# Two-layer trunk of state-space, differential-attention and gated feed-forward blocks

A Trainium2 kernel in Tile, and a series of changes to it. Each change is traced through the code, then its result is given.

For each of two layers the kernel normalises 1024 token rows, projects them, runs a state-space branch and a four-head differential attention branch, merges both, and applies a gated feed-forward block. Many float32 operands are split into two F32R parts, and most feed-forward products use a seven-product block scheme fed by two software rings, `W` for weights and `A7` for the gate results that pass through the DRAM tiles `gd`. TensorE accumulates in PSUM tiles of the `mm`, `sm` and `bg` pools, while VectorE and ScalarE evacuate these and, with GpSimd, prepare SBUF tiles, most of them from the 40 slots of tag `s4`. Background generators in `bg` advance at most one step per `bg.tick()`, and a store handed to `store` is issued by `flush` at the start of the following tick. Semaphores are generated from the order in which the code names reads and writes, so a load depends on a store only when the store stands earlier in that order.

## The inputs

The reference program's inputs, by name, type and shape:

~~~text
x: float32 [1, 1024, 1024]
positions: int32 [1, 1024]
norm_mix: float32 [2, 1024]
w_in: float32 [2, 1024, 2048]
ssm_lambda_re: float32 [2, 32, 64]
ssm_lambda_im: float32 [2, 32, 64]
ssm_log_step: float32 [2, 32]
ssm_b_re: float32 [2, 32, 64, 16]
ssm_b_im: float32 [2, 32, 64, 16]
ssm_c_re: float32 [2, 32, 16, 64]
ssm_c_im: float32 [2, 32, 16, 64]
ssm_d: float32 [2, 32, 16]
ssm_w_glu: float32 [2, 512, 1024]
ssm_norm: float32 [2, 512]
lambda_q1: float32 [2, 64]
lambda_k1: float32 [2, 64]
lambda_q2: float32 [2, 64]
lambda_k2: float32 [2, 64]
attn_subln: float32 [2, 128]
w_out: float32 [2, 1024, 1024]
norm_ffn: float32 [2, 1024]
w_up: float32 [2, 1024, 5632]
w_conv: float32 [2, 3, 5632]
b_conv: float32 [2, 5632]
w_down: float32 [2, 2816, 1024]
norm_final: float32 [1024]
~~~

## The kernel

This version passes the check below. Parts that the changes do not touch are left out, as marked.

~~~python
import math
from contextlib import ExitStack
import concourse.bass as bass
import concourse.tile as tile
from concourse import mybir
from concourse.masks import make_identity
from concourse._compat import with_exitstack
F32 = mybir.dt.float32
F32R = mybir.dt.float32r
BF16 = mybir.dt.bfloat16
I32 = mybir.dt.int32
AF = mybir.ActivationFunctionType
ALU = mybir.AluOpType
AX = mybir.AxisListType
MAGIC = 12582912.0
TWO_PI = 2.0 * math.pi
PARTS = [6.0, 0.25, 0.03125, 0.001953125]
PARTS.append(TWO_PI - sum(PARTS))
LN2_HI = 0.693359375
LN2_LO = math.log(2.0) - LN2_HI
RSQRT_SEED = float(0x5F3759DF + 0x40000000 - 0x00400000)
DEPTH = 2
D = 1024
T = 1024
SSM = 512
NG = 32
NH = 4
FFN = 2816
NF = FFN // 128
EPS = 1e-6
ROT_HALF = 8
ROPE_THETA = 500000.0
DENSE = [("hv", 0), ("h", 1), ("u", 0), ("u", 1), ("h", 2), ("v", 1), ("h", 3)]
INV_FREQ = [1.0, 0.1939227432012558, 0.03760603070259094, 0.007292664609849453, 0.0014142135623842478, 0.00027424818836152554, 5.3182957344688475e-05, 1.0313385246263351e-05]
LG = 11
SY = 8
MASK = -(2.0 ** 100)
NW = 9
PAIRS = [3, 3, 3]
NPAIR = sum(PAIRS)
TAIL = list(range(2 * NPAIR, NF))
UP_ORDER = ["11", "12", "s2", "s1", "s3", "22", "s4"]
DN_ORDER = ["11", "12", "s2", "s3", "s1", "22", "s4"]
PARTNER = {"11": "11", "12": "21", "s4": "22", "22": "t4", "s1": "t1", "s2": "t2", "s3": "t3"}
@with_exitstack
def trunk_kernel(ctx: ExitStack, tc: tile.TileContext, A: dict, out: bass.AP, dbg: dict):
    nc = tc.nc
    V, G, PE, dma = nc.vector, nc.gpsimd, nc.tensor, nc.sync.dma_start
    x_in = A["x"][0]
    P4 = ctx.enter_context(tc.tile_pool(name="p4", bufs=40))
    P4W = ctx.enter_context(tc.tile_pool(name="p4w", bufs=NW))
    PC = ctx.enter_context(tc.tile_pool(name="pc", bufs=1))
    PW = ctx.enter_context(tc.tile_pool(name="pw", bufs=1))
    MM = ctx.enter_context(tc.tile_pool(name="mm", bufs=2, space=bass.MemoryType.PSUM))
    SM = ctx.enter_context(tc.tile_pool(name="sm", bufs=2, space=bass.MemoryType.PSUM))
    BG = ctx.enter_context(tc.tile_pool(name="bg", bufs=2, space=bass.MemoryType.PSUM))
    DR = ctx.enter_context(tc.tile_pool(name="dr", bufs=1, space=bass.MemoryType.DRAM))
    def s4(name):
        return P4.tile([128, 1024], F32, tag="s4", name=name)
    def w4(name):
        return P4W.tile([128, 1024], F32, tag="w4", name=name)
    def mmt(name):
        return MM.tile([128, 1024], F32, tag="mm", name=name)
    def smt(name):
        return SM.tile([128, 512], F32, tag="sm", name=name)
    def bgt(name):
        return BG.tile([128, 512], F32, tag="bg", name=name)
    def tiny(name, n=32):
        assert n <= 32
        return PW.tile([128, 32], F32, tag="tiny", bufs=13, name=name)[:, :n]
    def few(name, n):
        assert n <= 8
        return PW.tile([128, 8], F32, tag="few", bufs=8, name=name)[:, :n]
    def pair(name, n):
        assert n <= 2
        return PW.tile([128, 2], F32, tag="pair", bufs=14, name=name)[:, :n]
    def wk(name, n):
        assert n <= 256
        return PW.tile([128, 256], F32, tag="wk", bufs=2, name=name)[:, :n]
    def act(o, i, f, **kw):
        return nc.scalar.activation(o, i, f, **kw)
    def tt(o, a, b, op):
        V.tensor_tensor(o, a, b, op=op)
    def ts(o, a, s1, s2, op0, op1):
        V.tensor_scalar(o, a, s1, s2, op0, op1)
    def stt(o, a, s, b, op0, op1):
        return V.scalar_tensor_tensor(o, a, s, b, op0, op1)
    MUL, ADD, SUB = ALU.mult, ALU.add, ALU.subtract
    def show(name, src):
        if name in dbg:
            dma(dbg[name], src)
    class Tasks:
        def __init__(self):
            self.q, self.late = [], []
        def store(self, dst, src):
            self.late.append((dst, src))
        def flush(self):
            late, self.late = self.late, []
            for dst, src in late:
                dma(dst, src)
        def add(self, gen):
            e = [gen, 0]
            self.q.append(e)
            return e
        def step(self, e):
            if e[1] > 0:
                e[1] -= 1
                return
            n = next(e[0], self)
            if n is self:
                self.q.remove(e)
            else:
                e[1] = n or 0
        def tick(self):
            self.flush()
            for e in list(self.q):
                self.step(e)
        def finish(self, *es):
            es = es or self.q
            while any(e in self.q for e in es):
                self.tick()
    bg = Tasks()
    store = bg.store
    ident = PC.tile([128, 128], F32, name="ident")
    make_identity(nc, ident)
    cst = PC.tile([128, 4], F32, name="cst")
    sgn, twopi_s, halfpi, nsgn = (cst[:, i:i + 1] for i in range(4))
    for h, v in ((0, 1.0), (1, -1.0)):
        G.memset(cst[64 * h:64 * h + 64, 0:1], v)
        G.memset(cst[64 * h:64 * h + 64, 1:2], -v * TWO_PI)
        G.memset(cst[64 * h:64 * h + 64, 3:4], -v)
    G.memset(cst[:, 2:3], math.pi / 2)
    msk = PC.tile([1, 192], BF16, name="msk")
    G.memset(msk[:, 0:64], MASK)
    G.memset(msk[:, 64:128], 0.0)
    G.memset(msk[:, 128:192], 1.0)
    def pexp(o, x, n):
        t = tiny("pe_t", n)
        xc = tiny("pe_x", n)
        r = tiny("pe_r", n)
        ts(xc, x, -87.0, 88.0, ALU.max, ALU.min)
        ts(t, xc, 1.0 / math.log(2.0), MAGIC + 127.0, MUL, ADD)
        nf = tiny("pe_n", n)
        ts(nf, t, -(MAGIC + 127.0), None, ADD, ALU.bypass)
        stt(r, nf, -LN2_HI, xc, MUL, ADD)
        stt(r, nf, -LN2_LO, r, MUL, ADD)
        q = tiny("pe_q", n)
        ts(q, r, 1.0 / 5040, None, MUL, ALU.bypass)
        for d in (720, 120, 24, 6, 2, 1):
            stt(q, q, 1.0 / d, r, ADD, MUL)
        V.tensor_single_scalar(t.bitcast(I32), t.bitcast(I32), 23, op=ALU.logical_shift_left)
        stt(o, q, 1.0, t, ADD, MUL)
    def red2pi(r, th, n, times):
        src = th
        for _ in range(times):
            k = tiny("rd_k", n)
            ts(k, src, 1.0 / TWO_PI, MAGIC, MUL, ADD)
            ts(k, k, -MAGIC, None, ADD, ALU.bypass)
            for p in PARTS:
                stt(r, k, -p, src, MUL, ADD)
                src = r
        ts(r, r, math.pi, -math.pi, ALU.min, ALU.max)
    def sincos(s, c, r, n):
        a = tiny("sc_a", n)
        act(s, r, AF.Sin)
        act(a, r, AF.Abs)
        act(c, a, AF.Sin, scale=-1.0, bias=halfpi)
# ... lines 168 to 179 left out
            if it < 2:
                stt(y, a, 1.5, y, ADD, MUL)
            else:
                stt(a, a, 0.5, y, ADD, MUL)
                tt(y, y, a, ADD)
    def split(dst, src, eng):
        hi, lo = dst[:, 0:512], dst[:, 512:1024]
        act(hi.bitcast(F32R), src, AF.Copy)
        eng.tensor_tensor(lo.bitcast(F32R), src, hi, op=SUB)
        return hi.bitcast(F32R), lo.bitcast(F32R)
    class Ring:
        def __init__(self, alloc, depth, stages):
            self.alloc, self.depth, self.extra = alloc, depth, stages
            self.loads, self.nload, self.jobs, self.made, self.pos = [], 0, [], [], 0
            self.fences = []
        def load(self, fn):
            self.loads.append([fn, None])
            return len(self.loads) - 1
        def job(self, need, fn):
            self.jobs.append((need, fn))
        def src(self, h):
            return self.loads[h][1]
        def upto(self, n):
            while self.nload < min(n, len(self.loads)):
                e = self.loads[self.nload]
                e[1] = e[0]()
                self.nload += 1
        def pump(self, n):
            while len(self.made) < min([n, len(self.jobs)] + self.fences[:1]):
                need, fn = self.jobs[len(self.made)]
                self.upto(need + 1)
                self.made.append(fn(self.alloc(f"op{len(self.made)}")))
                self.upto(need + 1 + self.extra)
        def take(self, n=1):
            self.pump(self.pos + max(n, self.depth))
            r = self.made[self.pos:self.pos + n]
            self.pos += n
            return r
    class Seven:
        def __init__(self, ring, kind, srcs, need, eng):
            self.ring, self.kind, self.srcs, self.need, self.eng = ring, kind, srcs, need, eng
            self.tmp = None
        def block(self, name):
            h, c = self.srcs[name]
            return self.ring.src(h)[:, c:c + 512]
        def make(self, name, dst):
            k, b = self.kind, self.block
            p = {"11": lambda: b("11"), "12": lambda: b("12"), "21": lambda: b("21"), "22": lambda: b("22")}
            e = self.eng(name)
            if name not in p and self.tmp is None:
                self.tmp = s4("w7")
                x, y = self.tmp[:, 0:512], self.tmp[:, 512:1024]
                f = self.eng("f")
                if k == "s":
                    f.tensor_tensor(x, b("21"), b("22"), op=ADD)
                    f.tensor_tensor(y, x, b("11"), op=SUB)
                else:
                    f.tensor_tensor(x, b("12"), b("11"), op=SUB)
                    f.tensor_tensor(y, b("22"), x, op=SUB)
            if name in p:
                v = p[name]()
            elif name[1] in "12":
                v = self.tmp[:, 0:512] if name[1] == "1" else self.tmp[:, 512:1024]
            elif name == "s3":
                v = b("21")
                e.tensor_tensor(v, b("11"), v, op=SUB)
            elif name == "t3":
                v = b("12")
                e.tensor_tensor(v, b("22"), v, op=SUB)
            elif name == "s4":
                v = b("12")
                e.tensor_tensor(v, v, self.tmp[:, 512:1024], op=SUB)
            else:
                v = b("21")
                e.tensor_tensor(v, self.tmp[:, 512:1024], v, op=SUB)
            return split(dst, v, e)
    W = Ring(w4, NW, 2)
    A7 = Ring(lambda n: s4("a" + n), 6, 2)
    def wcols(w, k0, kn, c0, n):
        return w[k0 * 128:(k0 + kn) * 128, c0:c0 + n].rearrange("(k p) n -> p k n", p=128)
# ... lines 260 to 263 left out
            def load(k=k):
                st = s4("st")
                v = st.rearrange("p (k n) -> p k n", k=m)
                for src, c0 in parts:
                    dma(v[:, :, c0:c0 + src.shape[2]], src[:, k:k + m, :])
                return st
# ... lines 270 to 273 left out
    def take_plain(kn, n):
        per = 512 // n
        r = []
        for hi, lo in W.take(kn // per):
            for q in range(per):
                r.append((hi[:, q * n:q * n + n], lo[:, q * n:q * n + n]))
        return r
    def tile_load(src, name):
        def load():
            st = s4(name)
            dma(st if len(src.shape) == 2 else st.rearrange("p (k n) -> p k n", k=src.shape[1]), src)
            return st
        return load
    for l in range(DEPTH):
# ... lines 288 to 313 left out
        p0 = 0
        for np_ in PAIRS:
            sv = []
            for p in range(p0, p0 + np_):
# ... lines 318 to 326 left out
        for f in TAIL:
            h = W.load(tile_load(A["w_down"][l][128 * f:128 * f + 128, :], "wd"))
            for q in range(2):
                W.job(h, lambda d, h=h, q=q: split(d, W.src(h)[:, 512 * q:512 * q + 512], G))
    def mm3(o, l, r, first, last, go_on=False):
        PE.matmul(o, l[0], r[0], start=first, stop=False, skip_group_check=go_on)
        PE.matmul(o, l[0], r[1], start=False, stop=False, skip_group_check=go_on)
        PE.matmul(o, l[1], r[0], start=False, stop=last, skip_group_check=go_on)
    class Pieces:
        def __init__(self, name, kt, tn):
            self.name, self.kt, self.tn, self.t = name, kt, tn, {}
            assert kt * tn == 1024
        def tile(self, k, c):
            key = (k // self.kt, c // self.tn)
            if key not in self.t:
                self.t[key] = tuple(s4(f"{self.name}{q}") for q in "hl")
            return self.t[key]
        def put(self, k, kn, c, n, src, view=lambda v: v, eng=V):
            hi, lo = (view(t.rearrange("p (k n) -> p k n", k=self.kt)
                           [:, k % self.kt:k % self.kt + kn, c % self.tn:c % self.tn + n])
                      for t in self.tile(k, c))
            act(hi.bitcast(F32R), src, AF.Copy)
            eng.tensor_tensor(lo.bitcast(F32R), src, hi, op=SUB)
        def get(self, k, c, n):
            return tuple(t.bitcast(F32R).rearrange("p (k n) -> p k n", k=self.kt)
                         [:, k % self.kt, c % self.tn:c % self.tn + n] for t in self.tile(k, c))
        def tok(self, k, t):
            return self.get(k, 128 * t, 128)
    def gbc(src, name):
        g = s4(name)
        dma(g, src.partition_broadcast(128))
        return g
    squares, scaled, copies = [], [], []
    def norm_rows(xs, g, os):
        n = len(xs)
        ss, y = few("ss", n), few("rstd", n)
        for i, (x, o) in enumerate(zip(xs, os)):
            squares.append(act(o, x, AF.Square, accum_out=ss[:, i:i + 1]))
        newton(y, ss, n, 1.0 / D, EPS)
        for i, (x, o) in enumerate(zip(xs, os)):
            scaled.append(stt(o, x, y[:, i:i + 1], g, MUL, MUL))
    def turned(hs, k):
        n = 128 * len(hs)
        ps = bgt("nt")
        for q in range(2):
            for i, hn in enumerate(hs):
                PE.transpose(ps[:, q * n + 128 * i:q * n + 128 * i + 128],
                             hn[:, (k + q) * 128:(k + q + 1) * 128], ident)
        return ps[:, :2 * n].rearrange("p (k n) -> p k n", k=2)
    def norm_to(xs, g, H, ts_):
        hs = [s4("hn") for _ in xs]
        norm_rows(xs, g, hs)
        yield 1
        for k in range(0, 8, 2):
            H.put(k, 2, 128 * ts_[0], 128 * len(hs), turned(hs, k))
            if k % 4 == 2:
                yield
    cosr = PC.tile([128, 8, 8], F32, name="cosr")
    sinr = PC.tile([128, 8, 8], F32, name="sinr")
# ... lines 386 to 400 left out
    ud = [DR.tile([8, 128, 128], F32, name=f"ud{i}") for i in range(2 * 4)]
    yd = [DR.tile([128, 1024], F32, name=f"yd{i}") for i in range(2 * 4)]
    xm = [DR.tile([128, 1024], F32, name=f"xm{i}") for i in range(8)]
    gd = [[DR.tile([128, 1024], F32, name=f"gd{l}_{f}") for f in range(NF)] for l in range(2)]
    xd = [DR.tile([128, 1024], F32, name=f"xd{i}") for i in range(8)]
    pk = [[DR.tile([128, 512], F32, name=f"pk{l}_{b}") for b in range(16)] for l in range(2)]
    rt = [[[DR.tile([128, 1024], F32, name=f"rt{l}_{q}_{i}") for i in range(2)] for q in range(4)] for l in range(2)]
    pw1 = [[DR.tile([128, 384], F32, name=f"pw{l}_{b}") for b in range(16)] for l in range(2)]
    od = [[DR.tile([128, 1024], F32, name=f"od{l}_{h}") for h in range(NH)] for l in range(2)]
    kd = [[DR.tile([16, 8, 256], F32, name=f"kd{l}_{o}") for o in range(4)] for l in range(2)]
    def clear_kd():
        zero = s4("zero")
        G.memset(zero[0:16], 0.0)
        for l in range(2):
            for o in range(4):
                dma(kd[l][o][:, :, 0:128], zero[0:16].rearrange("p (g n) -> p g n", g=8))
    def s5_prelude(l, P):
        rw, pt, dt_ = s4("rw"), s4("pt"), s4("D8")
        def row(src, c):
            r = rw[0:32, c:c + 128]
            dma(r[:, 0:64], src)
            dma(r[:, 64:128], src)
            return r
# ... lines 424 to 430 left out
        X = Xt.rearrange("p (s g c) -> p s g c", s=2, c=16)
# ... lines 432 to 456 left out
        XC = XCt.rearrange("p (s g c) -> p s g c", s=2, c=16)
# ... lines 458 to 486 left out
        mag8 = PW.tile([128, 32], F32, tag="mag8", bufs=2, name="mag8")
# ... lines 488 to 525 left out
        Y = Yt.rearrange("p (s g c) -> p s g c", s=2, c=16)
# ... lines 527 to 555 left out
    def s5_tables(l, P):
# ... lines 557 to 584 left out
        def second(b, W4, Gt, wg):
# ... lines 586 to 593 left out
            W1 = PW.tile([128, 2, 192], F32, tag="W1", bufs=3, name="W1")
# ... lines 595 to 602 left out
        for b in range(16):
            held.append(first(b))
            yield
            if len(held) > 1:
                second(*held.pop(0))
        while held:
            yield 1
            second(*held.pop(0))
    def s5_run(l, mag8, more, ready):
        quads, batches = {}, {}
        def load_quad(r):
            if r > 7:
                return
            UT = s4("UT")
            o, g4 = r // 2, slice(4 * (r % 2), 4 * (r % 2) + 4)
            dma(UT[:, 512:1024].rearrange("p (g m) -> p g m", g=4),
                ud[4 * l + o].rearrange("g p m -> p g m")[:, g4])
            for j in range(8):
                dma(UT[16 * j:16 * j + 16, 0:512].rearrange("p (g m) -> p g m", g=4),
                    kd[l][o][:, g4, (8 - j) * 16:(8 - j) * 16 + 128])
            quads[r] = UT
        def load_batch(b):
            if b > 15:
                return
            C = s4("C")
            for i in range(2):
                dma(C[:, 256 * i:256 * i + 256], rt[l][b // 4][i][:, 256 * (b % 4):256 * (b % 4) + 256])
            dma(C[:, 512:1024], pk[l][b])
            W1 = PW.tile([128, 2, 192], F32, tag="W1", bufs=3, name="W1m")
            dma(W1.rearrange("p g n -> p (g n)"), pw1[l][b])
            batches[b] = C, W1
        def states(b):
            C, W1 = batches[b]
            UT = quads[b // 2]
            u = lambda g: UT[:, 512 + 128 * (2 * (b % 2) + g):640 + 128 * (2 * (b % 2) + g)]
            ps = bgt("sx")
            for g in range(2):
                PE.matmul(ps[:, 128 * g:128 * g + 128], W1[:, g, 0:128], u(g), start=True, stop=True)
                PE.matmul(ps[:, 256 + 128 * g:384 + 128 * g], W1[:, g, 64:192], u(g), start=True, stop=True)
            Wt = s4("Wt")
            pr, z0, Z = Wt[:, 0:512], Wt[:, 512:768], Wt[:, 768:1024]
# ... lines 644 to 652 left out
        def results(b):
            C, _ = batches.pop(b)
            UT, pr = quads[b // 2], outs.pop(b)
            u = lambda g: UT[:, 512 + 128 * (2 * (b % 2) + g):640 + 128 * (2 * (b % 2) + g)]
            Tt = lambda g: UT[:, 128 * (2 * (b % 2) + g):128 + 128 * (2 * (b % 2) + g)]
            py = bgt("sy")
            for g in range(2):
                o_ = py[:, 128 * g:128 * g + 128]
                PE.matmul(o_, Tt(g), u(g), start=True, stop=False)
                PE.matmul(o_[:, 1:128], C[:, 512 + 128 * g:640 + 128 * g], pr[:, 128 * g:128 * g + 127],
                          start=False, stop=False)
                PE.matmul(o_[:, 1:128], C[:, 768 + 128 * g:896 + 128 * g],
                          pr[:, 256 + 128 * g:256 + 128 * g + 127], start=False, stop=True)
            if b % 4 == 0:
                ys[0] = s4("yt")
# ... lines 668 to 678 left out
        for b in range(16):
            if b == 8 and 4 not in quads:
                while not more():
                    yield
                yield
# ... lines 684 to 698 left out
    def lam_of(l, P):
        P["nl"] = nl = PW.tile([128, 1], F32, tag="nl", bufs=2, name="nl")
        P["gs"] = gs = PW.tile([128, 128], F32, tag="gs", bufs=1, name="gs")
        yield 4
        L = wk("lamv", 256).rearrange("p (v d) -> p v d", v=4)
# ... lines 704 to 714 left out
        pexp(e, s, 2)
        tt(nl, e[:, 1:2], e[:, 0:1], SUB)
        ts(nl, nl, -li, None, ADD, ALU.bypass)
    def rotary(x):
        v = x.rearrange("p (t c d) -> p t c d", t=8, d=64)
        t1, t2 = v[:, :, :, 0:8], v[:, :, :, 8:16]
        sh = [128, 8, 2, 8]
        cb = cosr.unsqueeze(2).to_broadcast(sh)
        sb = sinr.unsqueeze(2).to_broadcast(sh)
        a, b = wk("ra", 256), wk("rb", 256)
        f = lambda v: v.rearrange("p (t c d) -> p t c d", t=8, d=8)
        a1, a2, b1, b2 = f(a[:, 0:128]), f(a[:, 128:256]), f(b[:, 0:128]), f(b[:, 128:256])
        tt(a1, t1, cb, MUL)
        tt(b1, t2, sb, MUL)
        tt(a2, t2, cb, MUL)
        tt(b2, t1, sb, MUL)
        tt(t1, a1, b1, SUB)
        tt(t2, a2, b2, ADD)
    def head_operands(qr, kr):
        q3, k3, KL = [s4("Qa"), s4("Qb")], [s4("Ka"), s4("Kb")], s4("KL")
        lo, up = slice(0, 64), slice(64, 128)
        for half in range(2):
            cols = slice(512 * half, 512 * half + 512)
            ps = bgt("qt")
            for t in range(4):
                c = (4 * half + t) * 128
                PE.transpose(ps[:, 128 * t:128 * t + 128], qr[:, c:c + 128], ident)
            act(q3[0][lo, cols].bitcast(F32R), ps[lo], AF.Copy)
            act(q3[1][up, cols].bitcast(F32R), ps[up], AF.Copy)
            tt(q3[0][up, cols].bitcast(F32R), ps[lo], q3[0][lo, cols], SUB)
            tt(q3[1][lo, cols].bitcast(F32R), ps[up], q3[1][up, cols], SUB)
            yield
            ps = bgt("kt")
            for t in range(4):
                c = (4 * half + t) * 128
                PE.transpose(ps[:, 128 * t:128 * t + 128], kr[:, c:c + 128], ident)
            act(k3[0][lo, cols].bitcast(F32R), ps[lo], AF.Copy)
            act(k3[1][up, cols].bitcast(F32R), ps[up], AF.Copy)
            act(k3[0][up, cols].bitcast(F32R), ps[lo], AF.Copy)
            act(k3[1][lo, cols].bitcast(F32R), ps[up], AF.Copy)
            tt(KL[lo, cols].bitcast(F32R), ps[lo], k3[0][lo, cols], SUB)
            tt(KL[up, cols].bitcast(F32R), ps[up], k3[1][up, cols], SUB)
            yield
        return q3, k3, KL
    class Attend:
        def __init__(self, l, qk, done, P):
            self.l, self.qk, self.done, self.P = l, qk, done, P
            self.ops, self.v, self.live, self.fin, self.at, self.merged = {}, {}, {}, set(), 0, 0
        def prepare(self):
            for h in range(NH):
                while ("h", h) not in self.done or self.at < 8 * h - 3:
                    yield
                qr, kr = self.qk.pop(h)
                for t in (qr, kr):
                    rotary(t)
                yield
                self.ops[h] = yield from head_operands(qr, kr)
        def scores(self, h, i):
            q3, k3, KL = self.ops[h]
            n = 128 * (i + 1)
            nb = 1 if n <= 512 else 2
            w_ = n // nb
            qc = slice(128 * i, 128 * i + 128)
            m, nm, s = pair("am", 2), pair("anm", 2), pair("as", 2)
            p = []
            for c in range(2):
                ps = mmt("sc")
                hp = slice(64 * c, 64 * c + 64)
                for b in range(nb):
                    o = ps[:, 512 * b:512 * b + w_]
                    kc = slice(b * w_, b * w_ + w_)
                    last = b == nb - 1
                    PE.matmul(o, q3[c][:, qc].bitcast(F32R), k3[c][:, kc].bitcast(F32R), start=True, stop=False)
                    PE.matmul(o, q3[c][hp, qc].bitcast(F32R), KL[hp, kc].bitcast(F32R), start=False, stop=not last)
                    if last:
                        PE.matmul(o[:, w_ - 64:w_], msk[:, 0:128], msk[:, 128:192], start=False, stop=True)
                sv = ps.rearrange("p (b n) -> p b n", b=2)[:, 0:nb, 0:w_]
                V.tensor_reduce(out=m[:, c:c + 1], in_=sv, axis=AX.XY, op=ALU.max)
                ts(nm[:, c:c + 1], m[:, c:c + 1], -0.125, None, MUL, ALU.bypass)
                if nb == 2 or c == 0:
                    et = s4(f"e{c}")
                e = et if nb == 2 else et[:, 512 * c:512 * c + 512]
                act(e[:, :n].rearrange("p (b n) -> p b n", b=nb), sv, AF.Exp,
                    bias=nm[:, c:c + 1], scale=0.125, accum_out=s[:, c:c + 1])
                p.append(e)
            self.live[h, i] = p, s
        def weigh(self, h, i):
            n = 128 * (i + 1)
            p, s = self.live[h, i]
            r = pair("ar", 2)
            V.reciprocal(r, s)
            cf = pair("acf", 1)
            stt(cf, s[:, 0:1], self.P["nl"], r[:, 1:2], MUL, MUL)
            stt(p[0][:, :n], p[1][:, :n], cf, p[0][:, :n], MUL, ADD)
            self.live[h, i] = p[0], r
        def turn(self, h, i):
            p, r = self.live[h, i]
            wT = s4("wT")
            for b0 in range(0, i + 1, 4):
                bn = min(4, i + 1 - b0)
                ps = bgt("wt")
                for b in range(bn):
                    c = (b0 + b) * 128
                    PE.transpose(ps[:, 128 * b:128 * b + 128], p[:, c:c + 128], ident)
                act(wT[:, 128 * b0:128 * (b0 + bn)], ps[:, :128 * bn], AF.Copy)
            self.live[h, i] = wT, r
        def values(self, h, i):
            wT, r = self.live.pop((h, i))
            v = self.v[h]
            if i == 0:
                self.oh = s4("oh")
            if i % 4 == 0:
                self.ss = few("oss", 4)
            po = bgt("po")[:, 0:128]
            for b in range(i + 1):
                PE.matmul(po, wT[:, 128 * b:128 * b + 128], v[:, 128 * b:128 * b + 128],
                          start=b == 0, stop=b == i)
            j = wk("oj", 128)
            act(j, po, AF.Square, scale=r[:, 0:1], accum_out=self.ss[:, i % 4:i % 4 + 1])
            ts(self.oh[:, 128 * i:128 * i + 128], po, r[:, 0:1], None, MUL, ALU.bypass)
        def norm(self, h, half):
            y = few("orstd", 4)
            newton(y, self.ss, 4, 1.0 / 128, EPS)
            for i in range(4):
                o = self.oh[:, 512 * half + 128 * i:512 * half + 128 * i + 128]
                stt(o, o, y[:, i:i + 1], self.P["gs"], MUL, MUL)
            cols = slice(512 * half, 512 * half + 512)
            store(od[self.l][h][:, cols], self.oh[:, cols])
        def run(self):
            seq = [(h, i) for h in range(NH) for i in range(8)]
            scored = turned = normed = None
            while self.at < len(seq) or scored or turned or normed:
                while turned and turned[0] not in self.v:
                    yield
                if normed:
# ... lines 850 to 853 left out
                nxt = None
                if self.at < len(seq) and seq[self.at][0] in self.ops:
                    nxt = seq[self.at]
                    self.at += 1
# ... lines 858 to 867 left out
        def merge(self, M):
            order = [(h, half) for half in range(2) for h in range(NH)]
            got = {}
            def load(j):
                if j < len(order) and order[j] in self.fin and j not in got:
                    h, half = order[j]
                    got[j] = s4("ohm")[:, 0:512]
                    dma(got[j], od[self.l][h][:, 512 * half:512 * half + 512])
            for j, (h, half) in enumerate(order):
                while order[j] not in self.fin:
                    yield
                if j not in got:
                    load(j)
                    yield 1
                for q in (1, 2):
                    load(j + q)
                oh = got[j]
                ps = bgt("ot")
                for t in range(4):
                    PE.transpose(ps[:, 128 * t:128 * t + 128], oh[:, 128 * t:128 * t + 128], ident)
                for q in range(2):
                    M.put(4 + h, 1, 512 * half + 256 * q, 256, ps[:, 256 * q:256 * q + 256].unsqueeze(1))
# ... lines 890 to 892 left out
    def gelu_of(l, n, yls):
        yield 1
        yls[n] = s4("yl")
        dma(yls[n], yd[4 * l + n])
        yield 2
        act(yls[n], yls[n], AF.Gelu_apprx_tanh)
    def gelu_split(yls, Y, free):
        while not free():
            yield
        for half in range(2):
            for n in range(4):
                v = yls[n].rearrange("p (j m) -> p m j", j=8)
                Y.put(n, 1, 512 * half, 512, v[:, 64 * half:64 * half + 64, :],
                      lambda w: w[:, 0, :].rearrange("p (m j) -> p m j", j=8))
                if n % 2:
                    yield
    def glu(l, Y, M, att):
# ... lines 910 to 913 left out
        def rows_out(tp):
# ... lines 915 to 923 left out
            for s in range(2):
                t = 2 * tp + s
                ps = bgt("zt")
                for n in range(4):
                    PE.transpose(ps[:, 128 * n:128 * n + 128], zt(t)[:, 128 * n:128 * n + 128], ident)
                M.put(0, 4, 128 * t, 128, ps.rearrange("p (k n) -> p k n", k=4))
                yield
# ... lines 931 to 946 left out
    def conv_tables(l, P):
        n = s4("cvn")[0:44, 0:512].rearrange("p (j n) -> p j n", j=4)
        for j in range(3):
            dma(n[:, j, :], A["w_conv"][l, j].rearrange("(t p) -> t p", p=128))
        dma(n[:, 3, :], A["b_conv"][l].rearrange("(t p) -> t p", p=128))
        yield 2
        ps = bgt("cv")
        for j in range(4):
            PE.transpose(ps[:, 44 * j:44 * j + 44], n[:, j, :], ident[0:44, 0:44])
        c = PW.tile([128, 4, 44], F32, tag="cv", name="cv")
        act(c.rearrange("p j t -> p (j t)"), ps[:, 0:176], AF.Copy)
        P["cv"] = c
    H = Pieces("hT", 2, 512)
# ... lines 960 to 980 left out
    def scratch():
        yield SY
        clear_kd()
        with tc.issue_after(scaled[-1].ins), tc.issue_after(copies[-1].ins):
            rope_tables()
    bg.add(scratch())
    tabs = [{}, {}]
    def tables(l):
        yield from s5_prelude(l, tabs[l])
        yield from s5_tables(l, tabs[l])
    for l in range(DEPTH):
# ... lines 992 to 1028 left out
        Y = Pieces("yT", 2, 512)
        att = Attend(l, qk, done, tabs[l])
        def ssm():
            while ("u", 0) not in done or tab in bg.q or tabs[l]["rot"] in bg.q:
                yield
            yls = {}
            gel = []
            yield from s5_run(l, tabs[l]["mag8"], lambda: ("u", 1) in done,
                              lambda n: gel.append(bg.add(gelu_of(l, n, yls))))
            yield
            yield from gelu_split(yls, Y, lambda: ("h", 3, 1) in done and not any(e in bg.q for e in gel))
        ssm_e = bg.add(ssm())
        bg.add(att.prepare())
# ... lines 1042 to 1060 left out
        M = Pieces("mT", 4, 256)
        turned_out = glu(l, Y, M, att)
        X = []
# ... lines 1064 to 1068 left out
        B = {n: Pieces("b" + n, 2, 512) for n in PARTNER.values()}
        def norm_ffn(tp):
# ... lines 1071 to 1078 left out
            def old(n, k, q):
                return B[n].tile(k, c)[q].rearrange("p (k n) -> p k n", k=2)[:, :, c:c + 256]
            def three(k):
# ... lines 1082 to 1085 left out
                act(x3, p12, AF.Copy)
                tt(x1, p12, old("11", k, 0), SUB)
                tt(x1, x1, old("11", k, 1), SUB)
                tt(x2, p22, x1, SUB)
                tt(x3, p22, x3, SUB)
                B["t2"].put(k, 2, c, 256, x2)
                B["t1"].put(k, 2, c, 256, x1)
# ... lines 1093 to 1102 left out
            for k in (0, 2, 4, 6):
# ... lines 1104 to 1107 left out
                if 0 < k < 6:
                    for q in range(2):
                        sums.tensor_tensor(xs[k // 2 - 1], xs[k // 2 - 1], old("21", k - 2, q), op=SUB)
                yield
        def out_product(ps, k0, w, t):
            for k in range(4):
                mm3(ps, M.tok(k0 + k, t), w[k], k == 0, k == 3)
        for i in range(2):
            w = take_plain(4, 512)
            for t in range(8):
                while turned_out[t // 2] in bg.q:
                    bg.tick()
                if i == 0:
                    ps = smt("wo")
# ... lines 1122 to 1127 left out
                tt(xs, xs, ps, ADD)
                bg.tick()
        w = [take_plain(4, 512) for _ in range(2)]
        for t in range(8):
            while att.merged < 4 + 4 * (t // 4):
                bg.tick()
            ps = mmt("wo")
            for i in range(2):
                out_product(ps[:, 512 * i:512 * i + 512], 4, w[i], t)
                if i == 0:
                    bg.tick()
            tt(X[t], X[t], ps, ADD)
            bg.tick()
            if t % 2:
                e = norm_ffn(t // 2)
                next(e)
                bg.add(e)[1] = 2
        def product(o, n, first):
            w = W.take()[0]
            for k in range(4):
                mm3(o, tuple(v[:, 128 * k:128 * k + 128] for v in w), B[PARTNER[n]].get(k, 0, 512),
                    first and k == 0, k == 3, not first)
            bg.tick()
        def conv(n, f, u):
            ft = f + NF * n
            c = s4(f"c{n}")
            act(c, u, AF.Identity, scale=cv[:, 2, ft:ft + 1], bias=cv[:, 3, ft:ft + 1])
            stt(c[:, 1:], u[:, :1023], cv[:, 1, ft:ft + 1], c[:, 1:], MUL, ADD)
            stt(c[:, 2:], u[:, :1022], cv[:, 0, ft:ft + 1], c[:, 2:], MUL, ADD)
            return c
        def up(f):
            ac, b = mmt("upa"), smt("upb")
            a, c = ac[:, 0:512], ac[:, 512:1024]
            u0, u1 = s4("u0"), s4("u1")
            lo, hi = slice(0, 512), slice(512, 1024)
            product(a, "11", True)
            act(u0[:, lo], a, AF.Copy)
            while late:
                dma(*late.pop())
            if f == NF - 1:
                W.fences.pop(0)
                W.pump(W.pos + NW)
                A7.pump(A7.pos + 2)
            product(b, "12", True)
            tt(u0[:, lo], u0[:, lo], b, ADD)
            yield
            product(a, "s2", False)
            act(u0[:, hi], a, AF.Copy)
            product(c, "s1", True)
            product(a, "s3", False)
            act(u1[:, lo], a, AF.Copy)
            tt(u1[:, hi], u1[:, lo], c, ADD)
            d = bgt("upd")
            product(d, "22", True)
            tt(u1[:, lo], u1[:, lo], d, SUB)
            product(c, "s4", False)
            tt(u0[:, hi], u0[:, hi], c, ADD)
            if f < NF - 1:
                late.append((gd[l][f], gate(f, u0, u1)))
            else:
                bg.add(last_gate(f, u0, u1))[1] = LG
        def gate(f, u0, u1):
            cs = [conv(1, f, u1), conv(0, f, u0)]
            act(cs[1], cs[1], AF.Silu)
            tt(cs[1], cs[1], cs[0], MUL)
            return cs[1]
        def last_gate(f, u0, u1):
            store(gd[l][f], gate(f, u0, u1))
            yield
        p0 = 0
        for np_ in PAIRS:
            sv = []
            for p in range(p0, p0 + np_):
# ... lines 1201 to 1208 left out
        for f in TAIL:
            h = A7.load(tile_load(gd[l][f], "g"))
            for q in range(2):
                A7.job(h, lambda d, h=h, q=q: split(d, A7.src(h)[:, 512 * q:512 * q + 512], V))
        late = []
        ups = [up(0), up(1)]
        for e in ups:
            next(e)
        bg.finish()
        W.fences.pop(0)
        for f in range(NF):
            e = ups[f] if f < 2 else up(f)
            for _ in e:
                pass
        last = l == DEPTH - 1
        X = {}
        def residual(t):
            if t not in X:
                X[t] = s4(f"xf{t}")
                dma(X[t], xm[t])
            return X[t]
        for np_ in PAIRS:
            chain = None
            for n in DN_ORDER:
                As, Bs = A7.take(np_), W.take(np_)
                if n == "11" and not X:
                    for t in range(4):
                        residual(t)
                if n in ("11", "s1"):
                    chain = [mmt("dnc"), mmt("dnc")]
                for t in range(4):
                    if n in ("12", "22"):
                        o = (smt if t % 2 else bgt)("dn")
                    else:
                        o = chain[t // 2][:, 512 * (t % 2):512 * (t % 2) + 512]
# ... lines 1244 to 1248 left out
                    xb = xa if n in ("11", "12", "s2", "s4") else residual(t + 4)
                    lo, hi = slice(0, 512), slice(512, 1024)
                    if n in ("11", "12"):
                        tt(xa[:, lo], xa[:, lo], o, ADD)
                    elif n in ("s2", "s4"):
                        tt(xa[:, hi], xa[:, hi], o, ADD)
                    elif n == "s1":
                        tt(xb[:, hi], xb[:, hi], o, ADD)
                    elif n == "22":
                        tt(xb[:, lo], xb[:, lo], o, SUB)
                    else:
                        x2 = xb.rearrange("p (i n) -> p i n", i=2)
                        tt(x2, x2, o.unsqueeze(1).to_broadcast([128, 2, 512]), ADD)
                bg.tick()
        H = Pieces("hT", 2, 512)
        gn = gbc(A["norm_final"] if last else A["norm_mix"][l + 1], "gn")
        def finish_rows(rows):
            if last:
                os_ = [s4("o") for _ in rows]
                norm_rows([X[t] for t in rows], gn, os_)
                for o, t in zip(os_, rows):
                    dma(out[0, 128 * t:128 * t + 128, :], o)
                yield
            else:
                for t in rows:
                    store(xd[t], X[t])
                yield from norm_to([X[t] for t in rows], gn, H, rows)
        As, Bs = A7.take(2 * len(TAIL)), W.take(2 * len(TAIL))
        for t in range(8):
            for i in range(2):
                ps = (smt if t % 2 else bgt)("dn")
                for q in range(len(TAIL)):
                    mm3(ps, tuple(v[:, 128 * (t % 4):128 * (t % 4) + 128] for v in As[2 * q + t // 4]),
                        Bs[2 * q + i], q == 0, q == len(TAIL) - 1)
                xs = X[t][:, 512 * i:512 * i + 512]
                tt(xs, xs, ps, ADD)
                bg.tick()
            if last and t >= 6:
                bg.add(finish_rows([t]))
            elif t % 2:
                bg.add(finish_rows([t - 1, t]))
        bg.finish()
_INS = ["x", "positions", "norm_mix", "w_in", "ssm_lambda_re", "ssm_lambda_im", "ssm_log_step",
# ... lines 1292 to 1294 left out
def kernel(**inputs):
# ... lines 1296 to 1299 left out
    from concourse.bass_utils import run_bass_kernel_spmd as _run
    nc = _bacc.Bacc("TRN2", target_bir_lowering=False, num_devices=1)
    arrays, args = {}, {}
    for name in _INS:
        a = _np.ascontiguousarray(inputs[name])
        arrays[f"in_{name}_dram"] = a
        args[name] = nc.dram_tensor(f"in_{name}_dram", a.shape, _mybir.dt.from_np(a.dtype), kind="ExternalInput").ap()
    o = nc.dram_tensor("out_0_dram", (1, T, D), F32, kind="ExternalOutput").ap()
# ... lines 1308 to 1312 left out
~~~

## The check

Each version is built for the chip and then run in the instruction-level simulator with its race detector on. The run must end, and the outputs must be finite and agree with the reference within bounds. A version can fail by a data race (a PSUM bank conflict among them), a semaphore race, a deadlock, NaN or inf, wrong values, a read of memory that it has not written, or a refusal by the build. The simulator fills memory that was never written with NaN and refuses most reads of bytes that still belong to an earlier tile. Tile gives a tile its slot at its first write; tiles of one tag take their slots in the order in which the code first writes them, while other ready work may be reordered; a deadlock over slots is found when the kernel is built.

## Change 1, to the kernel above

~~~diff
--- before.py
+++ after.py
@@ -32,11 +32,11 @@
 ROPE_THETA = 500000.0
 DENSE = [("hv", 0), ("h", 1), ("u", 0), ("u", 1), ("h", 2), ("v", 1), ("h", 3)]
 INV_FREQ = [1.0, 0.1939227432012558, 0.03760603070259094, 0.007292664609849453, 0.0014142135623842478, 0.00027424818836152554, 5.3182957344688475e-05, 1.0313385246263351e-05]
-LG = 11
+LG = 19
 SY = 8
 MASK = -(2.0 ** 100)
 NW = 9
-PAIRS = [3, 3, 3]
+PAIRS = [2, 2, 2, 3]
 NPAIR = sum(PAIRS)
 TAIL = list(range(2 * NPAIR, NF))
 UP_ORDER = ["11", "12", "s2", "s1", "s3", "22", "s4"]
~~~

The change raises `LG`, the tick delay before `last_gate`, from 11 to 19 and regroups the nine feed-forward pairs from three groups of three into groups of 2, 2, 2 and 3. Two things are to be checked: whether the store of the last `gd` tile is issued before the `A7` ring issues its load, and whether the 40 `s4` slots suffice while `u0` and `u1` wait for `last_gate`.

`last_gate` enters `bg` as the final act of `up(NF - 1)` with count 19. Ticks 1 to 19 lower the count, tick 20 runs `store(gd[l][f], gate(f, u0, u1))`, and `flush` in tick 21 issues the DMA. Each down step closes with one `bg.tick()`. `A7` has 63 pair jobs before the tail; `self.upto(need + 1 + self.extra)` reaches the load of `f = 21` after job 65 (from zero), the first of `f = 19`. The steps take 42 jobs by twos and 21 by threes, so `self.pump(self.pos + max(n, self.depth))` first asks for 66 jobs at `pos` 60. That is step 28, after 27 ticks, so the store comes first and the load depends on it.

Until tick 20 a two-pair group keeps four source tiles, two loads ahead and two `w7` tiles per ring, 16 together. When `W` reaches the three-pair group it has eight loads and no `w7` yet. Six `A7` operands, eight residual rows, `u0`, `u1` and two `conv` results bring 34 of 40. After tick 20 `u0` and `u1` are gone, and the 22 tiles of the three-pair group in both rings, six operands, eight rows and the stored gate result make at most 37, so every request is met.

Verdict: it passes the check.

Result: the version passed the check.

## Change 2, on top of change 1

~~~diff
--- before.py
+++ after.py
@@ -1162,18 +1162,22 @@
             lo, hi = slice(0, 512), slice(512, 1024)
             product(a, "11", True)
             act(u0[:, lo], a, AF.Copy)
-            while late:
-                dma(*late.pop())
+            bg.tick()
             if f == NF - 1:
                 W.fences.pop(0)
+                W.depth = NW
                 W.pump(W.pos + NW)
                 A7.pump(A7.pos + 2)
             product(b, "12", True)
             tt(u0[:, lo], u0[:, lo], b, ADD)
+            bg.tick()
             yield
             product(a, "s2", False)
             act(u0[:, hi], a, AF.Copy)
+            bg.tick()
+            c = bgt("upc")
             product(c, "s1", True)
+            bg.tick()
             product(a, "s3", False)
             act(u1[:, lo], a, AF.Copy)
             tt(u1[:, hi], u1[:, lo], c, ADD)
~~~

The change replaces the loop draining `late` in `up` with `bg.tick()`, adds further ticks, sets `W.depth` to `NW` in the last `up`, and moves accumulator `c` into a `bgt` tile. Two things are to be checked: whether the two `bg` slots suffice while `upc` stays live through "s4" beside `upd`, and whether every gate result in `late` reaches its `gd` tile before `A7` loads it.

`c = bgt("upc")` holds one `bg` slot until `tt(u0[:, hi], u0[:, hi], c, ADD)`; `d = bgt("upd")` takes the other and is last read by `tt(u1[:, lo], u1[:, lo], d, SUB)`. Both are requested after the `yield` in `up`, and `bg.finish()` empties the queue before any `up` resumes, so no background task competes for a slot. The next `up` takes the slots that these two `tt` calls free, and two suffice. `W.depth = NW` rewrites the 9 that `Ring(w4, NW, 2)` already set.

Every `up` below `NF - 1` ends with `late.append((gd[l][f], gate(f, u0, u1)))`, on a plain local list. The removed `dma(*late.pop())` was what sent those entries to DRAM. `bg.tick()` calls `flush`, which drains `self.late`, another list that only `store` fills.

So 21 gate results of each layer never reach DRAM. In the last `up` of layer 0, `A7.pump(A7.pos + 2)` makes operands of the pairs starting at `f = 0`, and their load of `gd[0][0]` has no store before it. It reads DRAM never written, which the simulator filled with NaN.

Verdict: it produces NaN or inf.

Result: the version produced NaN or inf.

~~~text
NonfiniteError: gd0_0_121 has 131072 nan elements, 100%
~~~

## Change 3, to the kernel above

~~~diff
--- before.py
+++ after.py
@@ -32,7 +32,7 @@
 ROPE_THETA = 500000.0
 DENSE = [("hv", 0), ("h", 1), ("u", 0), ("u", 1), ("h", 2), ("v", 1), ("h", 3)]
 INV_FREQ = [1.0, 0.1939227432012558, 0.03760603070259094, 0.007292664609849453, 0.0014142135623842478, 0.00027424818836152554, 5.3182957344688475e-05, 1.0313385246263351e-05]
-LG = 11
+LG = 19
 SY = 8
 MASK = -(2.0 ** 100)
 NW = 9
~~~

The change raises `LG`, the number of ticks that `last_gate` waits after the final `up`, from 11 to 19 and leaves `PAIRS` at three groups of three. Two things are to be checked: whether the 40 `s4` slots suffice while `u0` and `u1` are held for the longer wait, and whether the store into `gd[l][NF - 1]` is issued before the `A7` ring issues its load of that tile.

In the down loop a group of three pairs keeps six source tiles, two loads ahead and three `w7` tiles per ring, 22 for `W` and `A7` together. Six `A7` operands, eight residual rows, `u0` and `u1` bring the count to 38 of 40. `gate` adds two `conv` tiles in tick 20, when both rings have made all 63 pair jobs and the pair sources are free. The slots suffice.

One `bg.tick()` closes each step. Ticks 1 to 19 only lower the count of `last_gate`. Tick 20, closing step 20, runs `store(gd[l][f], gate(f, u0, u1))`, which appends to `self.late`; `flush` issues that DMA in tick 21, which closes step 21.

Step 21 opens with `A7.take(np_)` at `pos` 60, which pumps to 66 jobs. Job 65 (from zero) is the first of `f = 19`, and `self.upto(need + 1 + self.extra)` with `extra` 2 then issues the load of `f = 21`. That load precedes its only store by one tick, so nothing makes it wait. In layer 0 it reads DRAM never written, which the simulator filled with NaN.

Verdict: it produces NaN or inf.

Result: the version produced NaN or inf.

~~~text
NonfiniteError: gd0_21_142 has 131072 nan elements, 100%
~~~
